# A change to a kernel

A Trainium2 kernel in raw Bass. Each change is traced through the code before it is run; then its result is given, and at the end why.

## The inputs

From the reference program:

~~~python
D_MODEL = 2048
BATCH = 1
SEQ = 256
DEPTH = 1
GLA_W = 3 * D_MODEL // 8
MLSTM_W = 3 * D_MODEL // 8
SGU_W = D_MODEL - GLA_W - MLSTM_W
GLA_HEADS = 4
GLA_DV = GLA_W // GLA_HEADS
GLA_DK = GLA_DV // 2
GLA_GATE_RANK = 16
GLA_GATE_TAU = 16.0
MLSTM_HEADS = 4
MLSTM_DV = MLSTM_W // MLSTM_HEADS
MLSTM_DK = MLSTM_DV // 2
CONV_WIDTH = 4
SGU_GROUPS = 4
SGU_CH = SGU_W // SGU_GROUPS
SGU_BLOCK = 128
REC_CHUNK = 64
D_FF = -(-8 * D_MODEL // 768) * 256
EPS = 1e-6
kernel_name = "hymba_style_gla_mlstm_gmlp_hybrid"
_drawn_inputs = setup_inputs
def setup_inputs(seed: int = 0) -> dict:
    key = jax.random.key(seed)
    ks = jax.random.split(key, 20)
    L, D = DEPTH, D_MODEL
    nrm = lambda k, shape, scale: jax.random.normal(k, shape, jnp.float32) * scale
    p = sum(_proj_sizes())
    gk = GLA_HEADS * GLA_DK
    mk = MLSTM_HEADS * MLSTM_DK
    return {
        "x": nrm(ks[0], (BATCH, SEQ, D), 1.0),
        "norm_mix": 1.0 + nrm(ks[1], (L, D), 0.1),
        "w_in": nrm(ks[2], (L, D, p), D ** -0.5),
        "gla_a2": nrm(ks[3], (L, GLA_GATE_RANK, gk), GLA_GATE_RANK ** -0.5),
        "gla_ab": nrm(ks[4], (L, gk), 0.1),
        "gla_norm": 1.0 + nrm(ks[5], (L, GLA_W), 0.1),
        "ml_conv": nrm(ks[6], (L, CONV_WIDTH, 2 * mk), CONV_WIDTH ** -0.5),
        "ml_ib": nrm(ks[7], (L, MLSTM_HEADS), 0.1),
        "ml_fb": 3.0 + 3.0 * jax.random.uniform(ks[8], (L, MLSTM_HEADS), jnp.float32),
        "ml_norm": 1.0 + nrm(ks[9], (L, MLSTM_W), 0.1),
        "sgu_ln_g": 1.0 + nrm(ks[10], (L, SGU_W), 0.1),
        "sgu_ln_b": nrm(ks[11], (L, SGU_W), 0.1),
        "sgu_w": nrm(ks[12], (L, SGU_GROUPS, SGU_BLOCK, SGU_BLOCK), SGU_BLOCK ** -0.5),
        "sgu_b": 1.0 + nrm(ks[13], (L, SGU_GROUPS, SGU_BLOCK), 0.1),
        "w_out": nrm(ks[14], (L, D, D), D ** -0.5),
        "norm_ffn": 1.0 + nrm(ks[15], (L, D), 0.1),
        "w_gu": nrm(ks[16], (L, D, 2 * D_FF), D ** -0.5),
        "w_down": nrm(ks[17], (L, D_FF, D), D_FF ** -0.5),
        "norm_final": 1.0 + nrm(ks[18], (D,), 0.1),
    }
def setup_inputs(seed=0):
    import zlib
    import numpy as np
    out = dict(_drawn_inputs(seed))
    spreads = {}
    factors = {'gla_ab': 3.929, 'ml_ib': 64.0, 'sgu_ln_b': 2.737}
    for name, (base, spread) in spreads.items():
        noise = np.random.default_rng([zlib.crc32(name.encode()), seed]).standard_normal(out[name].shape)
        drawn = base * np.exp(spread * noise) if base else spread * noise
        out[name] = __import__('jax').numpy.asarray(drawn.astype(out[name].dtype))
    for name, factor in factors.items():
        out[name] = (out[name] * factor).astype(out[name].dtype)
    return out
~~~

## The kernel

This version passes the check below. Parts that the changes do not touch are left out, as marked.

~~~python
from contextlib import ExitStack
import concourse.bass as bass
from concourse import mybir
F32 = mybir.dt.float32
F32R = mybir.dt.float32r
I8 = mybir.dt.int8
ALU = mybir.AluOpType
ACT = mybir.ActivationFunctionType
AX_X = mybir.AxisListType.X
P = 128
D = 2048
T = 256
NB = T // P
H = 4
DV = 192
DK = 96
AW = H * DV
CW = D - 2 * AW
RANK = 16
TAU = 16.0
FF = 5632
EPS = 1e-6
KC = D // P
FC = FF // P
GW = 512
UC = 2
R = 4
GELU_C1 = 0.044715
GELU_C0 = 0.7978845608028654
GQ, GK, GV, GG, GA1 = 0, 384, 768, 1536, 2304
MQ, MK, MV, MO, MI, MF = 2320, 2704, 3088, 3856, 4624, 4628
SU, SV = 4632, 5144
IN_GROUPS = [(GQ, GW, 0), (GW, GW, GW), (2048, 272, 2048), (1024, GW, 1024), (1536, GW, 1536),
             (MQ, GW, MQ), (MQ + GW, GW, MQ + GW), (MO + GW, 264, MO + GW),
             (SV, GW, 0), (SU, GW, MQ), (MQ + 1024, GW, MQ + 1024), (MO, GW, MO)]
TOKW = 4632
UPG = KC // UC
UPD = FC // UC
NG_IN, NG_OUT, NG_FF, NG_DN = len(IN_GROUPS), D // GW, FF // GW, D // GW
U_OUT = NG_IN * UPG
U_FF = U_OUT + NG_OUT * UPG
U_DN = U_FF + NG_FF * 2 * UPG
FF_ORDER = [("gate", 2, 0, 0), ("gate", 3, 1, 1), ("gate", 4, 2, 2), ("gate", 5, 3, 3), ("seven", 0, 4, 4),
            ("gate", 6, 6, 8), ("gate", 7, 7, 9), ("seven", 1, 8, 10)] + [("up", k, 8 + k, 12 + k) for k in range(2, UPG)]
FF_SLOTS = 20
FF_BASE = U_FF + 2 * UPG - FF_SLOTS
FF_SLOT_OF = [-4, -3, -2, -1] + [v + d for kind, _k, _i, v in FF_ORDER for d in ((0, 1) if kind == "seven" else (0,))]
V_DN = FF_BASE + FF_SLOTS * NG_FF
MIX_A, MIX_C, MIX_B = [0, 1, 2], [6, 7], [3, 4, 5]
LEVEL_AT, AT_O_A, AT_OT_A = 38, 70, 82
AT_IF, AT_RAW, AT_AM, AT_MB = 66, 74, 78, 87
CONV_AT = [79, 84, 88, 93]
AT_V, AT_U, AT_LN, AT_MIXED, AT_OT_C = 76, 87, (83, 85), 88, 93
AT_TANH, AT_SC, AT_O_B, AT_OT_B, AT_MO = 95, 96, 99, 103, 100
MIXED_A, MIXED_C, MIXED_B = 6, 10, 16
WARM, WARM_X, WARM_W = 8, 4, 5
X_AHEAD = {0: (0,), 2: (1,), 4: (2, 3)}
LAST = 3
# ... lines 59 to 77 stand in the diff
        for kind, k in groups:
            out.append((kind, half, k, q, v))
            q += 2 if kind in ("pair", "seven") else 1
            v += {"pair": 2, "seven": 4}.get(kind, 1)
    return out, v
DOWN, V_END = down_order()
SLOT_OF = {}
for _kind, _half, _k, _q, _v in DOWN:
    SLOT_OF[_q] = _v
    if _kind in ("pair", "seven"):
# ... lines 88 to 94 stand in the diff
def hybrid_layer(nc, x, norm_mix, w_in, gla_a2, gla_ab, gla_norm, ml_conv, ml_ib, ml_fb, ml_norm,
                 sgu_ln_g, sgu_ln_b, sgu_w, sgu_b, w_out, norm_ffn, w_gu, w_down, norm_final, out):
    ctx = ExitStack()
    with ctx:
        def sb(name, shape, dt=F32, where=None, align=32):
            return (where or ctx).enter_context(nc.sbuf_tensor(name, shape, dt, align_bytes=align))
        sems = {}
        def sem(name):
            if name not in sems:
                sems[name] = ctx.enter_context(nc.semaphore(name))
            return sems[name]
        ident = sb("ident", [P, P])
        cols = sb("cols", [P, 36])
        stat = sb("stat", [P, 96])
        ss_x, ms_x, rs_x = stat[:, 0:2], stat[:, 2:4], stat[:, 4:6]
        ss_h, ms_h, rs_h = stat[:, 6:14], stat[:, 14:16], stat[:, 16:18]
        half_rs_h, half_rs2_h = stat[:, 18:20], stat[:, 20:22]
        ss_f, ms_f, rs_f = stat[:, 22:30], stat[:, 30:32], stat[:, 32:34]
        ss_a, ms_a, rs_a = stat[:, 34:42], stat[:, 42:50], stat[:, 50:58]
        minus_half = stat[:, 58:66]
        bn_c = stat[:, 66:78]
        mv_c = stat[:, 78:82]
        rs_c = stat[:, 82:84]
        tot_h, tot_f = stat[:, 84:86], stat[:, 86:88]
        stat_b = sb("stat_b", [P, 80])
        aT = stat_b[:, 0:8]
        mT = stat_b[:, 8:16]
        maxT = stat_b[:, 16:24]
        em = stat_b[:, 24:32]
        den = stat_b[:, 32:40]
        rden = stat_b[:, 40:48]
        ss_b, ms_b, rs_b, fac_b = stat_b[:, 48:56], stat_b[:, 56:64], stat_b[:, 64:72], stat_b[:, 72:80]
        raw = sb("raw", [P, R, UC * GW], align=1024)
        w_hi = sb("w_hi", [P, R, UC * GW], F32R)
        w_lo = sb("w_lo", [P, R, UC * GW], F32R)
        wide = ExitStack()
        hT_hi = sb("hT_hi", [P, KC, T], F32R, wide)
        hT_lo = sb("hT_lo", [P, KC, T], F32R, wide)
# ... lines 133 to 139 stand in the diff
        ff_sum = sb("ff_sum", [P, 2, UC, GW])
        ff_hi = sb("ff_hi", [P, UC, 4, P], F32R)
        ff_lo = sb("ff_lo", [P, UC, 4, P], F32R)
        x1_kept = nc.dram_tensor("x1_kept", (T, D), F32, kind="Internal").ap()
        early = ExitStack()
        mixT_hi = sb("mixT_hi", [P, KC, T], F32R, early, align=1024)
        mixT_lo = sb("mixT_lo", [P, KC, T], F32R, early, align=1024)
        tok = sb("tok", [P, NB, TOKW], where=early)
        qT = sb("qT", [DK, H, T], where=early)
        kT = sb("kT", [DK, H, T], where=early)
        cum = sb("cum", [DK, H, T], where=early)
        gwork = sb("gwork", [DK, 2080 + H * T], where=early)
        scA = sb("scA", [P, H, T], where=early)
        scB = sb("scB", [P, H, P], where=early)
        levels = sb("levels", [P, 8, P], I8, early)
        gates = sb("gates", [H, 6, T], where=early)
        cols96 = sb("cols96", [DK, 36], where=early)
        ib_fb = sb("ib_fb", [H, 2], where=early)
        a2 = sb("a2", [RANK, H * DK], where=early)
        ga1T = sb("ga1T", [RANK, T], where=early)
        ones = sb("ones", [P, T], where=early)
        mixT_rows = scA[:, 0, :]
        early.close()
        late = ExitStack()
        actT_hi = sb("actT_hi", [P, FC, T], F32R, late, align=1024)
# ... lines 165 to 178 stand in the diff
        rowsN = tok[:, :, :].rearrange("p b n -> p (b n)")[0:KC, 6200:6328]
        rowsA = mixT_rows[0:KC + H, 0:P]
        rowsB = mixT_rows[0:H + 32, P:P + DK]
        x1f = x1[:, :, :].rearrange("p b n -> p (b n)")
        gn_row, mn_row = x1f[:, 0:AW], x1f[:, AW:2 * AW]
        lng_row, lnb_row = x1f[:, 1536:2048], x1f[:, 2048:2560]
        sguw = x1f[:, 2560:3072].rearrange("p (g s) -> p g s", g=H)
        sguT = x1f[:, 3072:3584].rearrange("p (g s) -> p g s", g=H)
        g_dif = gwork[:, 0:H * T]
        g_q = gwork[:, H * T:H * T + H * T // 2]
        g_tmp = gwork[:, H * T:2 * H * T]
# ... lines 190 to 196 stand in the diff
                    (s_hi[:, g0:g1, 3, :], a21(actT_lo, g0, g1), a21(actT_lo32, g0, g1)))
        def gl_u(b):
            return tok[:, b, GG:GG + GW]
        def gl_v(b):
            return tok[:, b, GV:GV + GW]
        mraw = gwork[:, 0:2 * H * PAD].rearrange("p (g t) -> p g t", g=2 * H)
        cumf = cum[:, :, :].rearrange("p h t -> p (h t)")
        qTf = qT[:, :, :].rearrange("p h t -> p (h t)")
        kTf = kT[:, :, :].rearrange("p h t -> p (h t)")
        acc = ctx.enter_context(nc.psum_tensor("acc", [P, 4, GW], F32))
        mx = ctx.enter_context(nc.psum_tensor("mx", [P, 4, GW], F32))
        loaded = [sem(f"w_loaded{s}") for s in range(R)]
        hi_ready, lo_ready, unit_used = sem("w_hi_ready"), sem("w_lo_ready"), sem("unit_used")
        def weights(w, row0, c0, width):
            return w[row0:row0 + UC * P, bass.ds(c0, width)].rearrange("(k p) n -> p k n", p=P)
        block = ctx.enter_context(nc.Block())
        @block.sync
        def _(sp):
            def load(w, u, slot, row0, c0, width, first=False):
                if not first:
                    sp.wait_ge(lo_ready, u - R + 1)
                sp.dma_start(raw[:, slot, 0:UC * width].rearrange("p (k n) -> p k n", k=UC),
                             weights(w, row0, c0, width)).then_inc(loaded[slot], 16)
            sp.dma_start(rowsN[:, :], norm_mix.rearrange("(c p) -> c p", p=P)).then_inc(sem("norm_loaded"), 16)
            for u in range(U_OUT):
                for q in X_AHEAD.get(u, ()):
                    for b in range(NB):
                        sp.dma_start(xin[:, b, q * GW:(q + 1) * GW],
                                     x[b * P:(b + 1) * P, q * GW:(q + 1) * GW]).then_inc(sem(f"x_loaded{b}{q}"), 16)
                c0, width, _at = IN_GROUPS[u // UPG]
                load(w_in, u, u % R, (u % UPG) * UC * P, c0, width, first=u < R)
            u = U_OUT
            for n, k in OUT_ORDER:
                load(w_out, u, u % R, k * UC * P, n * GW, GW)
                u += 1
            for k in range(2 * UPG):
                load(w_gu, U_FF + k, k % R, (k % UPG) * UC * P, FF if k >= UPG else 0, GW)
            def load_ff(j, k, i, up):
                sp.wait_ge(lo_ready, j * FF_SLOTS + (FF_BASE + FF_SLOT_OF[i] + 1))
                sp.dma_start(raw[:, i % R, :].rearrange("p (k n) -> p k n", k=UC),
                             weights(w_gu, k * UC * P, j * GW + (FF if up else 0), GW)).then_inc(loaded[i % R], 16)
            for j in range(1, NG_FF):
                for kind, k, i, _v in FF_ORDER:
                    if kind == "seven":
                        load_ff(j, k, i, False)
                        load_ff(j, k, i + 1, True)
                    else:
                        load_ff(j, k, i, kind == "up")
            def load_down(n, k, q):
                sp.wait_ge(lo_ready, SLOT_OF.get(q - R, V_DN + q - R - U_DN) + 1)
                sp.dma_start(raw[:, q % R, :].rearrange("p (k n) -> p k n", k=UC),
                             weights(w_down, k * UC * P, n * GW, GW)).then_inc(loaded[q % R], 16)
            for kind, half, k, q, _v in DOWN:
                if kind in ("pair", "seven"):
                    load_down(2 * half, k, q)
                    load_down(2 * half + 1, k, q + 1)
                else:
                    load_down(2 * half + (kind == "right"), k, q)
            for b in range(NB):
                for q in range(4):
                    sp.wait_ge(sem(f"y{b}_ready"), q + 1)
                    sp.dma_start(out[b * P:(b + 1) * P, q * GW:(q + 1) * GW],
                                 x1[:, b, q * GW:(q + 1) * GW]).then_inc(sem("y_stored"), 16)
            sp.wait_ge(sem("y_stored"), 16 * 4 * NB)
        @block.gpsimd
        def _(pool):
# ... lines 263 to 270 left out
            link(pool.memset(ident[:, :], 0.0))
            pool.affine_select(out=ident[:, :], in_=ident[:, :], compare_op=ALU.not_equal, fill=1.0, base=0,
# ... lines 273 to 284 left out
                pool.dma_start(dst, src).then_inc(sem("small_loaded"), 16)
# ... lines 286 to 321 left out
            for b in range(NB):
                pool.dma_start(x1[:, b, :], x[b * P:(b + 1) * P, :]).then_inc(sem("x_again"), 16)
# ... lines 324 to 326 left out
            for b in range(NB):
                pool.dma_start(x1_kept[b * P:(b + 1) * P, :], x1[:, b, :]).then_inc(sem("x1_stored"), 16)
# ... lines 329 to 331 left out
            for b in range(NB):
                pool.dma_start(x1[:, b, :], x1_kept[b * P:(b + 1) * P, :]).then_inc(sem("x1_back"), 16)
# ... lines 334 to 338 left out
        def _(act):
            act.wait_ge(sem("ident_ready"), 1)
            act.activation(stat[:, 88:89], ident[:, 0:1], ACT.Copy).then_inc(sem("table_warm"), 1)
# ... lines 342 to 359 left out
                    act.wait_ge(sem("hT_lo_ready"), KC)
# ... lines 361 to 371 left out
            def squares(start, v0, ss, done):
                act.wait_ge(start, 1)
                for b in range(NB):
                    for h in range(H):
                        act.activation(tok[:, b, v0 + h * DV:v0 + (h + 1) * DV],
                                       mx[:, 2 * b + h // 2, (h % 2) * DV:(h % 2 + 1) * DV], ACT.Square,
                                       accum_out=ss[:, b * H + h:b * H + h + 1]).then_inc(done, 1)
            def out_squares(n):
                for b in range(NB):
                    act.wait_ge(sem("residual_added"), 2 * n + b + 1)
                    act.activation(scA[:, 0:2, :].rearrange("p h t -> p (h t)"), x1[:, b, n * GW:(n + 1) * GW],
                                   ACT.Square, accum_out=ss_h[:, b * NG_OUT + n:b * NG_OUT + n + 1])\
# ... lines 384 to 393 left out
                transposed_high(b % 4, 2 * b, hT_hi, lambda c: cols[:, c:c + 1], sem("hT_hi_ready"))
                high(b, b % R, GW, 16 * (b // R + 1), fresh=b < R)
            for u in range(UPG, U_FF):
# ... lines 397 to 400 left out
                if u in (8, 9):
                    b = u - 8
                    act.activation(junk, xin[:, b, :], ACT.Square, accum_out=ss_x[:, b:b + 1])\
# ... lines 404 to 449 left out
                for at, n_in, buf, col, name in ((AT_V, 18, gl_v, 0, "v"), (AT_U, 20, gl_u, MQ, "u")):
                    if u == at:
# ... lines 452 to 455 left out
                        for b in range(NB):
                            act.activation(buf(b), tok[:, b, col:col + GW], ACT.Square)\
# ... lines 458 to 475 left out
                    squares(sem("ml_o"), MV, ss_b, sem("ml_squared"))
                if u == AT_OT_B + 4:
                    for i in range(3):
                        mix_high(5 + i, i, 6 + 2 * i)
                for n in range(NG_OUT - 1):
                    if u == OUT_AT[n]:
                        out_squares(n)
                    if u == OUT_T_AT[n] + 4:
                        out_high(n)
            def gate_tanh(used, gates_read=None):
                act.wait_ge(unit_used, used)
                if gates_read is not None:
                    act.wait_ge(sem("act_ready"), gates_read)
                for b in range(NB):
                    act.activation(gate_s[:, b, :], acc[:, b, :], ACT.Tanh, scale=half_rs_h[:, b:b + 1])\
                       .then_inc(sem("gate_tanh"), 1)
            def act_high(groups, c):
                act.wait_ge(sem("actT_psum"), groups)
                act.activation(actT_hi[:, bass.ds(c, 4), :].rearrange("p c t -> p (c t)"),
                               mx[:, 0:2, :].rearrange("p k n -> p (k n)"), ACT.Copy).then_inc(sem("act_hi"), 1)
            def first_gate_up():
                for k in range(2 * UPG):
                    high(U_FF + k, k % R, GW, 16 * ((U_FF + k) // R + 1))
                    if k == 3:
                        out_squares(NG_OUT - 1)
                    if k == 6:
                        out_high(NG_OUT - 1)
                    if k == 11:
                        act.wait_ge(sem("rs_h2_ready"), 1)
                        gate_tanh(U_FF + UPG)
                act.wait_ge(sem("ff_sums_made"), 4)
                act.activation(ff_hi[:, :, :, :].rearrange("p k s n -> p (k s n)"),
                               ff_sum[:, 1, :, :].rearrange("p k n -> p (k n)"), ACT.Copy).then_inc(sem("ff_hi_ready"), 1)
            def ff_high(j, i, v, c0=0):
                act.wait_ge(loaded[i % R], j * (16 * 2 * UPG // R) + 16 * ((U_FF + i) // R + 1))
                act.wait_ge(unit_used, j * FF_SLOTS + (FF_BASE + v - R + 1))
                act.activation(w_hi[:, v % R, c0:UC * GW], raw[:, i % R, c0:UC * GW], ACT.Copy).then_inc(hi_ready, 1)
            def ff_sum_high(j, d, v, made):
                act.wait_ge(sem("ff_w_sums"), j * 4 + (made - 4))
                act.wait_ge(unit_used, j * FF_SLOTS + (FF_BASE + v - R + 1))
                act.activation(w_hi[:, v % R, :], ff_sum[:, d, :, :].rearrange("p k n -> p (k n)"), ACT.Copy)\
                   .then_inc(hi_ready, 1)
            def gate_up(j):
                for kind, k, i, v in FF_ORDER:
                    if kind == "up" and k == 4:
                        act.wait_ge(unit_used, j * FF_SLOTS + (FF_BASE + 12))
                        act.wait_ge(lo_ready, j * FF_SLOTS + (FF_BASE + 13))
                        act.activation(ff_sum[:, 0, 0, :], mx[:, 2, :], ACT.Copy).then_inc(sem("p1_kept"), 1)
                    ff_high(j, i, v)
                    if kind == "seven":
                        ff_high(j, i + 1, v + 1, GW)
                        ff_sum_high(j, 0, v + 2, 2 * k + 1)
                        ff_sum_high(j, 1, v + 3, 2 * k + 2)
                    if kind == "gate" and k == 5:
                        act_high(j, j * 4 - 4)
                    if kind == "up" and k == 6:
                        act.wait_ge(sem("gate_folded"), j * 2)
                        gate_tanh(j * FF_SLOTS + (FF_BASE + 14), j * 2)
            first_gate_up()
            with act.Fori(1, NG_FF) as j:
                gate_up(j)
# ... lines 537 to 543 stand in the diff
                act.wait_ge(loaded[q % R], 16 * (q // R + 1))
                act.wait_ge(unit_used, v - R + 1)
                act.activation(w_hi[:, v % R, c0:UC * GW], raw[:, q % R, c0:UC * GW], ACT.Copy).then_inc(hi_ready, 1)
            def sum_high(v, src, made):
                act.wait_ge(sem("w_sums"), made)
                act.wait_ge(unit_used, v - R + 1)
                act.activation(w_hi[:, v % R, :], src[:, :, :].rearrange("p k n -> p (k n)"), ACT.Copy).then_inc(hi_ready, 1)
            def summand_high(g0, g1):
                act.wait_ge(unit_used, V_DN)
                act.wait_ge(sem("act_lo"), NG_FF - 1)
                for hi, _lo, s in summands(g0, g1):
                    act.activation(hi, s, ACT.Copy).then_inc(sem("s_hi_ready"), 1)
            sevens = 0
            for i, (kind, half, k, q, v) in enumerate(DOWN):
                down_high(v, q)
                if kind == "pair":
                    down_high(v + 1, q + 1)
                if kind == "seven":
                    sevens += 1
                    down_high(v + 1, q + 1, GW)
                    sum_high(v + 2, gate_s, 2 * sevens - 1)
                    sum_high(v + 3, act_tok, 2 * sevens)
                if i in SPLIT_AT:
                    summand_high(*SPLIT[SPLIT_AT.index(i)])
                if i == 1:
                    act_high(NG_FF, 4 * (NG_FF - 1))
                if i in (FIRST_RIGHT + 1, FIRST_RIGHT + 3):
                    down_squares((i - FIRST_RIGHT) // 2)
            down_squares(2)
            down_squares(NG_DN - 1)
            act.wait_ge(sem("rs_f_ready"), 2)
            for q in range(4):
                y = x1[:, 1, q * GW:(q + 1) * GW]
                if q == NG_DN - 1:
                    act.wait_ge(sem("nf_times"), 2 * NG_DN)
                act.activation(y, y, ACT.Copy, scale=rs_f[:, 1:2]).then_inc(sem("y1_ready"), 1)
        @block.vector
        def _(dve):
            chain = [0]
            def step(ins):
                chain[0] += 1
                ins.then_inc(sem("dve_chain"), 1)
            def settle():
                dve.wait_ge(sem("dve_chain"), chain[0])
            def low(u, slot, width):
                dve.wait_ge(hi_ready, u + 1)
                dve.tensor_tensor(w_lo[:, slot, 0:UC * width], raw[:, slot, 0:UC * width],
                                  w_hi[:, slot, 0:UC * width].bitcast(F32), ALU.subtract).then_inc(lo_ready, 1)
            def transposed_low(bank, c, hi, lo, scale, done):
                for i in range(2):
                    dve.scalar_tensor_tensor(out=lo[:, c + i, :], in0=mx[:, bank, i * T:(i + 1) * T], scalar=scale(c + i),
                                             in1=hi[:, c + i, :].bitcast(F32), op0=ALU.mult, op1=ALU.subtract)\
                       .then_inc(done, 1)
            def mix_low(batch, bank, c):
                dve.wait_ge(sem("mix_hi"), 2 * (batch + 1))
                transposed_low(bank, c, mixT_hi, mixT_lo, lambda _c: 0.5, sem("mix_lo"))
            dve.wait_ge(sem("colsT_psum"), 1)
            dve.tensor_copy(cols[:, 0:KC], acc[:, 2, 0:KC]).then_inc(sem("cols_ready"), 1)
            for b in range(KC // 2):
                dve.wait_ge(sem("hT_hi_ready"), 2 * (b + 1))
                transposed_low(b % 4, 2 * b, hT_hi, hT_lo, lambda c: cols[:, c:c + 1], sem("hT_lo_ready"))
# ... lines 605 to 660 left out
            def out_add(n):
                dve.wait_ge(unit_used, OUT_DONE[n])
                dve.wait_ge(sem("x_again"), 16 * NB)
                for b in range(NB):
                    dst = x1[:, b, n * GW:(n + 1) * GW]
# ... lines 666 to 671 left out
            for u in range(UPG, U_FF):
# ... lines 673 to 710 left out
                    dve.wait_ge(sem("small_loaded"), 16 * 7)
# ... lines 712 to 755 left out
                if u in CONV_AT:
                    dve.wait_ge(sem("ml_q_raw"), 1)
                    dve.wait_ge(sem("ml_k_raw"), 1)
                    pair = [(c, (qT if c < H else kT)[:, c % H, :]) for c in (2 * CONV_AT.index(u), 2 * CONV_AT.index(u) + 1)]
                    for c, dst in pair:
                        step(dve.tensor_scalar(dst, mraw[:, c, 0:T], cols96[:, H + c:H + c + 1], None, ALU.mult))
                    for tap in range(1, 4):
                        for c, dst in pair:
# ... lines 764 to 877 left out
            def gated(tanhs):
                for b in range(NB):
                    dve.wait_ge(sem("gate_tanh"), tanhs + b + 1)
                    dve.scalar_tensor_tensor(out=gate_s[:, b, :], in0=gate_s[:, b, :], scalar=1.0, in1=acc[:, b, :],
                                             op0=ALU.add, op1=ALU.mult).then_inc(sem("gate_used"), 1)
            def up_part(b):
                return up_s[:, b, :]
            def activate_folded(groups, used):
                for b in range(NB):
                    if b == 0:
                        dve.wait_ge(sem("up_block0"), groups)
                        dve.wait_ge(sem("up_folded"), groups * 2)
# ... lines 890 to 892 left out
                    if b == 0:
                        dve.wait_ge(sem("gate_used"), groups * 2 + 2)
                        dve.wait_ge(sem("actT_psum"), groups)
                    dve.wait_ge(sem("up_whole"), groups * 2 + (b - 1))
                    dve.scalar_tensor_tensor(out=act_tok[:, b, :], in0=up_part(b), scalar=half_rs2_h[:, b:b + 1],
                                             in1=gate_s[:, b, :], op0=ALU.mult, op1=ALU.mult)\
                       .then_inc(sem("act_ready"), 1)
            def activate(used, gates_done):
                dve.wait_ge(unit_used, used)
                dve.wait_ge(sem("gate_used"), gates_done)
                for b in range(NB):
                    dve.scalar_tensor_tensor(out=act_tok[:, b, :], in0=acc[:, 2 + b, :], scalar=half_rs2_h[:, b:b + 1],
                                             in1=gate_s[:, b, :], op0=ALU.mult, op1=ALU.mult)\
                       .then_inc(sem("act_ready"), 1)
            def act_low(groups, c, summed=False):
                dve.wait_ge(sem("act_hi"), groups)
                d = bass.ds(c, 4)
                dve.tensor_tensor(actT_lo[:, d, :].rearrange("p c t -> p (c t)"), mx[:, 0:2, :].rearrange("p k n -> p (k n)"),
                                  actT_hi[:, d, :].rearrange("p c t -> p (c t)").bitcast(F32), ALU.subtract)\
                   .then_inc(sem("act_lo_made" if summed else "act_lo"), 1)
            def act_sums(j, g):
                a11, a12_, a21_, a22_ = (mx[:, 0, c * P:(c + 1) * P] for c in (0, 2, 1, 3))
                s1, s3 = (s_32[:, g, i, :].rearrange("p g n -> p (g n)") for i in range(2))
# ... lines 916 to 975 left out
            def ff_sum_low(j, d, v):
                dve.wait_ge(hi_ready, j * FF_SLOTS + (FF_BASE + v + 1))
                dve.tensor_tensor(w_lo[:, v % R, :], ff_sum[:, d, :, :].rearrange("p k n -> p (k n)"),
                                  w_hi[:, v % R, :].bitcast(F32), ALU.subtract).then_inc(lo_ready, 1)
            def ff_weight_sums(j, i, k, opening=False):
                a = i % R
                for slot in range(2):
                    dve.wait_ge(loaded[a + slot], j * (16 * 2 * UPG // R) + 16 * ((U_FF + i) // R + 1))
                if k == 1:
                    dve.wait_ge(lo_ready, j * FF_SLOTS + (FF_BASE + 8))
                elif opening:
                    dve.wait_ge(sem("ff_lo_ready"), 1)
                else:
                    dve.wait_ge(sem("gate_folded"), j * 2 - 2)
                    dve.wait_ge(sem("up_folded"), j * 2 - 2)
                dve.tensor_tensor(ff_sum[:, 0, :, :], raw[:, a + 1, :].rearrange("p (k n) -> p k n", k=UC),
                                  raw[:, a:a + 2, 0:GW], ALU.subtract).then_inc(sem("ff_w_sums"), 1)
                dve.wait_ge(sem("ff_w_sums"), j * 4 + (2 * k - 3))
                dve.tensor_tensor(ff_sum[:, 1, 0, :], raw[:, a + 1, GW:2 * GW], ff_sum[:, 0, 0, :], ALU.subtract)\
                   .then_inc(sem("ff_t2"), 1)
                dve.wait_ge(sem("ff_t2"), j * 2 + (k - 1))
                dve.tensor_tensor(ff_sum[:, 1, 1, :], raw[:, a, GW:2 * GW], ff_sum[:, 1, 0, :], ALU.subtract)\
                   .then_inc(sem("ff_w_sums"), 1)
            p1, t6, t7 = (ff_sum[:, i // 2, i % 2, :] for i in range(3))
            def fold_gate(j):
                dve.wait_ge(unit_used, j * FF_SLOTS + (FF_BASE + 14))
                dve.wait_ge(sem("p1_kept"), j)
                dve.tensor_tensor(t6, mx[:, 3, :], p1, ALU.add).then_inc(sem("t6_made"), 1)
                dve.tensor_tensor(acc[:, 0, :], acc[:, 0, :], p1, ALU.add).then_inc(sem("gate_folded"), 1)
                dve.wait_ge(sem("t6_made"), j)
                dve.tensor_tensor(t7, mx[:, 1, :], t6, ALU.add).then_inc(sem("t7_made"), 1)
                dve.wait_ge(sem("t7_made"), j)
                dve.tensor_tensor(acc[:, 1, :], acc[:, 1, :], t7, ALU.add).then_inc(sem("gate_folded"), 1)
            def fold_up(j):
                dve.wait_ge(sem("act_ready"), j * 2)
                dve.tensor_tensor(up_part(0), mx[:, 0, :], t6, ALU.add).then_inc(sem("up_folded"), 1)
                dve.tensor_tensor(up_part(1), mx[:, 0, :], t7, ALU.add).then_inc(sem("up_folded"), 1)
            def gate_up(j, opening=False, summed=True):
                for kind, k, i, v in FF_ORDER:
                    if kind == "seven":
                        ff_weight_sums(j, i, k, opening)
                    ff_low(j, i, v)
                    if kind == "seven":
                        ff_low(j, i + 1, v + 1, GW)
                        ff_sum_low(j, 0, v + 2)
                        ff_sum_low(j, 1, v + 3)
                    if kind == "gate" and k == 4:
                        if opening:
                            activate(FF_SLOTS + FF_BASE, 2)
                        else:
                            activate_folded(j - 1, j * FF_SLOTS + FF_BASE)
                    if kind == "gate" and k == 5:
                        act_low(j, j * 4 - 4, summed)
                        if summed:
                            act_sums(j, bass.ds(j - 1, 1))
                    if kind == "up":
                        if k == 5:
                            fold_gate(j)
                        if k == 6:
                            fold_up(j)
                        if k == 7:
# ... lines 1037 to 1045 stand in the diff
                else:
                    dve.wait_ge(unit_used, used)
                dst = x1[:, b, n * GW:(n + 1) * GW]
                dve.tensor_tensor(dst, acc[:, 2 * (n % 2) + b, :], dst, ALU.add).then_inc(sem("residual_added"), 1)
            def norm_row(n, b):
                dve.wait_ge(sem("f_squared"), 2 * n + b + 1)
                dve.wait_ge(sem("nf_loaded"), 16)
                y = x1[:, b, n * GW:(n + 1) * GW]
                dve.tensor_tensor(y, y, nf_row[:, n * GW:(n + 1) * GW], ALU.mult).then_inc(sem("nf_times"), 1)
            def down_low(v, q, c0=0):
                dve.wait_ge(hi_ready, v + 1)
                dve.tensor_tensor(w_lo[:, v % R, c0:UC * GW], raw[:, q % R, c0:UC * GW],
                                  w_hi[:, v % R, c0:UC * GW].bitcast(F32), ALU.subtract).then_inc(lo_ready, 1)
            def sum_low(v, src):
                dve.wait_ge(hi_ready, v + 1)
                dve.tensor_tensor(w_lo[:, v % R, :], src[:, :, :].rearrange("p k n -> p (k n)"),
                                  w_hi[:, v % R, :].bitcast(F32), ALU.subtract).then_inc(lo_ready, 1)
            def weight_sums(q, made, earlier):
                a = q % R
                if earlier is None:
                    dve.wait_ge(sem("act_ready"), 2 * NG_FF)
                else:
                    dve.wait_ge(lo_ready, earlier + 4)
                dve.wait_ge(loaded[a], 16 * (q // R + 1))
                dve.wait_ge(loaded[a + 1], 16 * (q // R + 1))
                dve.tensor_tensor(gate_s[:, :, :], raw[:, a + 1, :].rearrange("p (k n) -> p k n", k=UC),
                                  raw[:, a:a + 2, 0:GW], ALU.subtract).then_inc(sem("w_sums"), 1)
                dve.wait_ge(sem("actT_psum"), NG_FF)
                dve.wait_ge(sem("w_sums"), made - 1)
                step(dve.tensor_tensor(act_tok[:, 0, :], raw[:, a + 1, GW:2 * GW], gate_s[:, 0, :], ALU.subtract))
                settle()
                dve.tensor_tensor(act_tok[:, 1, :], raw[:, a, GW:2 * GW], act_tok[:, 0, :], ALU.subtract)\
                   .then_inc(sem("w_sums"), 1)
            def summand_low(batch):
                for i, (hi, lo, s) in enumerate(summands(*SPLIT[batch])):
                    dve.wait_ge(sem("s_hi_ready"), 3 * batch + i + 1)
                    dve.tensor_tensor(lo, s, hi.bitcast(F32), ALU.subtract).then_inc(sem("s_lo_ready"), 1)
            def folded_parts(half):
                x = [[x1[:, b, (2 * half + i) * GW:(2 * half + i + 1) * GW] for i in range(2)] for b in range(NB)]
                return x, gate_s[:, 0, :], gate_s[:, 1, :]
            def fold_banks(half, used):
                p1, p5, p6, p7 = (mx[:, i, :] for i in range(4))
                x, t6, t7 = folded_parts(half)
                dve.wait_ge(unit_used, used)
                dve.wait_ge(sem("x1_back"), 16 * NB)
                step(dve.tensor_copy(t6, p6))
                step(dve.tensor_tensor(x[0][0], p1, x[0][0], ALU.add))
                step(dve.tensor_tensor(x[0][1], p5, x[0][1], ALU.add))
                step(dve.tensor_tensor(x[1][1], p5, x[1][1], ALU.add))
                settle()
                step(dve.tensor_tensor(t6, p1, t6, ALU.add))
                settle()
                dve.tensor_tensor(t7, p7, t6, ALU.add).then_inc(sem("folded"), 1)
            def fold_sums(half):
                x, t6, t7 = folded_parts(half)
                dve.wait_ge(sem("folded"), half + 1)
                step(dve.tensor_tensor(x[0][1], x[0][1], t6, ALU.add))
                step(dve.tensor_tensor(x[1][0], x[1][0], t7, ALU.add))
                step(dve.tensor_tensor(x[1][1], x[1][1], t7, ALU.add))
                settle()
            sevens, earlier = 0, None
            for i, (kind, half, k, q, v) in enumerate(DOWN):
# ... lines 1108 to 1113 left out
                if kind == "pair":
# ... lines 1115 to 1117 left out
                if kind == "seven":
# ... lines 1119 to 1122 left out
                    sum_low(v + 2, gate_s)
# ... lines 1124 to 1126 left out
                    sum_low(v + 3, act_tok)
# ... lines 1128 to 1143 left out
            for b in range(NB):
# ... lines 1145 to 1149 left out
                if b == 0:
                    dve.wait_ge(sem("nf_times"), 2 * NG_DN - 1)
                    dve.wait_ge(sem("rs_f_ready"), 1)
                    for q in range(4):
                        y = x1[:, 0, q * GW:(q + 1) * GW]
                        dve.tensor_scalar(y, y, rs_f[:, 0:1], None, ALU.mult).then_inc(sem("y0_ready"), 1)
        @block.tensor
        def _(pe):
            def transpose(dst, src, n):
                return pe.transpose(dst, src, ident[0:n, 0:n])
# ... lines 1160 to 1168 left out
            def unit(u, slot, *rest):
                pe.wait_ge(lo_ready, u + 1)
                for b in range(NB):
                    ins = unit_block(b, slot, *rest)
# ... lines 1173 to 1187 left out
                    pe.wait_ge(sem("hT_lo_ready"), 2 * (b - 3))
# ... lines 1189 to 1195 left out
            def keep_warm(n):
                for _ in range(n):
                    pe.matmul(acc[:, 3, 0:P], ident[:, :], ident[:, :], start=True, stop=True)
# ... lines 1199 to 1238 left out
            def x1_transposed(n):
# ... lines 1240 to 1244 left out
                for i in range(4):
                    for b in range(NB):
                        c = 4 * n + i
                        ins = transpose(mx[:, (n % 2) * 2 + i // 2, (i % 2) * T + b * P:(i % 2) * T + (b + 1) * P],
                                        x1[:, b, c * P:(c + 1) * P], P)
# ... lines 1250 to 1254 left out
                        pe.wait_ge(sem("hT_lo_ready"), UC * (k + 1))
# ... lines 1256 to 1276 left out
                    pe.wait_ge(sem("hT_lo_ready"), KC)
# ... lines 1278 to 1300 left out
                    pe.wait_ge(sem("small_loaded"), 16 * 7)
# ... lines 1302 to 1389 left out
            def act_transposed(ready, banks_read=None):
# ... lines 1391 to 1393 left out
                for i in range(4):
                    for b in range(NB):
                        ins = transpose(mx[:, i // 2, (i % 2) * T + b * P:(i % 2) * T + (b + 1) * P],
                                        act_tok[:, b, i * P:(i + 1) * P], P)
# ... lines 1398 to 1444 left out
            def gate_up(j, opening=False):
                for kind, k, _i, v in FF_ORDER:
                    if v == 0:
                        pe.wait_ge(sem("gate_used"), j * 2)
                    if kind == "seven":
                        if opening and k == 0:
                            pe.wait_ge(sem("ff_lo_ready"), 1)
                        ff_seven(j, k, v)
                    else:
                        ff_unit(j, k, v, kind == "up")
                    if v == 0:
                        act_transposed(j * 2, None if opening else j - 1)
            first_gate_up()
            gate_up(1, True)
            with pe.Fori(2, NG_FF) as j:
                gate_up(j)
            opened = set()
# ... lines 1462 to 1468 left out
            def down_unit(v, k, half, right, last):
                pe.wait_ge(lo_ready, v + 1)
                for b in range(NB):
                    for i in range(UC):
                        a = [t[:, UC * k + i, b * P:(b + 1) * P] for t in (actT_hi, actT_lo)]
# ... lines 1474 to 1476 left out
            def down_seven(v, k, half, last, first):
                g = k // 2
                s1, s3 = ((s_hi[:, g, i, :], s_lo[:, g, i, :]) for i in range(2))
                s2, s4 = ((s_hi[:, g, 2 + i, :], t[:, 4 * g, P:2 * P]) for i, t in enumerate((actT_hi, actT_lo)))
                a11, a12_, a22_ = ((actT_hi[:, c, tb], actT_lo[:, c, tb])
# ... lines 1482 to 1489 left out
                pe.wait_ge(sem("s_lo_ready"), 3 * (1 + [g < g1 for _g0, g1 in SPLIT].index(True)))
# ... lines 1491 to 1506 left out
            for i, (kind, half, k, q, v) in enumerate(DOWN):
                final = kind in ("left", "right") and k == UPD - 1
                if kind == "seven":
                    down_seven(v, k, half, i == LAST_SEVEN[half], i in (2, FIRST_RIGHT))
                if kind in ("pair", "left"):
                    if half == 0 and k >= UPD - 2:
                        pe.wait_ge(sem("act_lo"), NG_FF)
                    down_unit(v, k, half, 0, final)
                if kind == "pair":
# ... lines 1516 to 1524 left out
            for b in range(NB):
                for k in range(UPD - LAST, UPD):
                    v = V_END - UPD + k
                    if b == 0:
                        pe.wait_ge(lo_ready, v + 1)
                    ins = unit_block(b, v % R, GW, actT_hi, actT_lo, UC * k, 2, False, k == UPD - 1)
# ... lines 1531 to 1536 left out
def kernel(**inputs):
# ... lines 1538 to 1542 left out
    for name in _INS:
# ... lines 1544 to 1547 left out
        args.append(nc.dram_tensor(f"in_{name}", a.shape, mybir.dt.from_np(a.dtype), kind="ExternalInput").ap())
# ... lines 1549 to 1552 left out
~~~

## The check

Each version is built for the chip and then run in the instruction-level simulator with its race detector on. The run must end, and the outputs must be finite and agree with the reference within bounds. A version can fail by a data race, a semaphore race, a deadlock, NaN or inf, wrong values, a read of memory that it has not written, or a refusal by the build. The simulator fills memory that was never written with NaN and refuses most reads of bytes that still belong to an earlier tile.

## Change 1, to the kernel above

~~~diff
--- before.py
+++ after.py
@@ -59,19 +59,20 @@
 OUT_ORDER = [(n, k) for n in (0, 1) for k in MIX_A + MIX_C] + [(n, k) for n in (0, 1) for k in MIX_B] \
     + [(n, k) for n in (2, 3) for k in range(UPG)]
 OUT_DONE = [U_OUT + max(i for i, (m, _k) in enumerate(OUT_ORDER) if m == n) + 1 for n in range(NG_OUT)]
-SUMMED = 9
+SUMMED = (9, 10)
+ADJACENT = (None, 5)
 def down_order():
     out, q, v = [], U_DN, V_DN
     odd = [1, 3, 5, 7, 9, 11, 13, 15, 17, 19]
     for half in range(2):
         lead = odd[:2] if half == 0 else []
-        between = odd[len(lead):len(lead) + SUMMED - 1]
-        rest = sorted(set(range(UPD)) - set(range(0, 2 * SUMMED, 2)) - set(lead) - set(between))
+        between = odd[len(lead):len(lead) + 8]
+        rest = sorted(set(range(UPD)) - set(range(0, 2 * SUMMED[half], 2)) - set(lead) - set(between))
         groups = [("pair", k) for k in lead]
-        for i in range(SUMMED):
+        for i in range(SUMMED[half]):
             groups.append(("seven", 2 * i))
-            if i < SUMMED - 1:
-                groups.append(("pair", between[i]))
+            if i != ADJACENT[half] and between:
+                groups.append(("pair", between.pop(0)))
         alone = (2, LAST)[half]
         groups += [("pair", k) for k in rest[:-alone]]
         groups += [("left", k) for k in rest[-alone:]] + [("right", k) for k in rest[-alone:]]
@@ -88,7 +89,7 @@
         SLOT_OF[_q + 1] = _v + 1
 LAST_SEVEN = [max(i for i, d in enumerate(DOWN) if d[0] == "seven" and d[1] == h) for h in range(2)]
 FIRST_RIGHT = [i for i, d in enumerate(DOWN) if d[1] == 1][0]
-SPLIT = [(0, 5), (5, 7), (7, SUMMED)]
+SPLIT = [(0, 5), (5, 7), (7, SUMMED[1])]
 SPLIT_AT = [1, 5, 9]
 OUT_AT = [112, 116, 123]
 OUT_T_AT = [111, 115, 122]
@@ -133,7 +134,7 @@
         wide.close()
         s_hi = sb("s_hi", [P, 10, 4, P], F32R)
         nf_row = sb("nf_row", [P, D])
-        junk_f = sb("junk_f", [P, 2 * GW])
+        junk_f = sb("junk_f", [P, GW])
         resid = ExitStack()
         x1 = sb("x1", [P, NB, D], where=resid)
         resid.close()
@@ -165,14 +166,14 @@
         actT_lo = sb("actT_lo", [P, FC, T], F32R, late, align=1024)
         gate_s = sb("gate_s", [P, NB, GW], where=late)
         act_tok = sb("act_tok", [P, NB, GW], where=late)
-        s_lo = sb("s_lo", [P, SUMMED, 2, P], F32R, late, align=512)
+        s_lo = sb("s_lo", [P, SUMMED[1], 2, P], F32R, late, align=512)
         up_s = sb("up_s", [P, NB, GW], where=late)
         late.close()
         plain = ExitStack()
         actT_hi32 = sb("actT_hi32", [P, FC, T], F32, plain, align=1024)
         actT_lo32 = sb("actT_lo32", [P, FC, T], F32, plain, align=1024)
         sb("plain_gap", [P, 2 * NB, GW], F32, plain)
-        s_32 = sb("s_32", [P, SUMMED, 2, P], F32, plain, align=512)
+        s_32 = sb("s_32", [P, SUMMED[1], 2, P], F32, plain, align=512)
         plain.close()
         xin = tok[:, :, :].rearrange("p b n -> p (b n)")[:, 0:NB * D].rearrange("p (b n) -> p b n", b=NB)
         junk = tok[:, :, :].rearrange("p b n -> p (b n)")[:, NB * D:NB * D + D]
@@ -190,7 +191,7 @@
         g_k = gwork[:, 2080:2080 + H * T]
         PAD = T + 4
         def a21(t, g0, g1):
-            return t[:, 0:4 * SUMMED, :].rearrange("p (g c) t -> p g c t", c=4)[:, g0:g1, 0, P:2 * P]
+            return t[:, 0:4 * SUMMED[1], :].rearrange("p (g c) t -> p g c t", c=4)[:, g0:g1, 0, P:2 * P]
         def summands(g0, g1):
             return ((s_hi[:, g0:g1, 0:2, :], s_lo[:, g0:g1, :, :], s_32[:, g0:g1, :, :]),
                     (s_hi[:, g0:g1, 2, :], a21(actT_hi, g0, g1), a21(actT_hi32, g0, g1)),
@@ -537,7 +538,7 @@
             def down_squares(n):
                 for b in range(NB):
                     act.wait_ge(sem("residual_added"), 2 * NG_OUT + 2 * n + b + 1)
-                    act.activation(junk_f[:, 0:GW], x1[:, b, n * GW:(n + 1) * GW], ACT.Square,
+                    act.activation(junk_f[:, :], x1[:, b, n * GW:(n + 1) * GW], ACT.Square,
                                    accum_out=ss_f[:, b * NG_DN + n:b * NG_DN + n + 1]).then_inc(sem("f_squared"), 1)
                     act.wait_ge(sem("f_squared"), 2 * n + b + 1)
             def down_high(v, q, c0=0):
@@ -1037,9 +1038,8 @@
                             gated(j * 2)
             first_gate_up()
             gate_up(1, True)
-            with dve.Fori(2, SUMMED + 1) as j:
+            with dve.Fori(2, SUMMED[1] + 1) as j:
                 gate_up(j)
-            gate_up(SUMMED + 1, summed=False)
             def down_add(n, b, used):
                 if n == NG_DN - 1 and b == 0:
                     dve.wait_ge(sem("last_block0"), 1)
~~~

### Trace

1. The hunks, in order.
 - Constants and `down_order`: `SUMMED` becomes (9, 10) and `ADJACENT` is (None, 5). This alters the order of pairs and sevens, and with it `q`, `v`, `SLOT_OF`, `V_END`.
 - `SPLIT`: the last range becomes (7, 10).
 - `junk_f`: from 4096 to 2048 bytes per partition. Every allocation after it moves.
 - `s_lo`, `s_32`: from 9 to 10 groups (9216 to 10240 bytes). `up_s` behind `s_lo` moves.
 - `a21`: the view now covers 40 chunks.
 - `down_squares`: writes `junk_f[:, :]`.
 - DVE loop: `Fori(2, 11)`, and the separate `gate_up(10, summed=False)` is removed.

2. DOWN order, half 0. `lead` = [1, 3] and `between` = [5, 7, ..., 19]. Sevens are k = 0, 2, ..., 16, with a pair after each of the first eight. `rest` = {18, 20, 21}, so pair 18 follows, then left and right of 20 and 21. This is the old order. There are 2 + 9 + 8 = 19 entries before pair 18, so it is entry 19.

3. DOWN order, half 1. `between` = [1, 3, ..., 15]. Sevens are k = 0..18, and i = 5 has no pair behind it. The eight pairs follow i = 0, 1, 2, 3, 4, 6, 7, 8, and i = 9 finds the list empty. `rest` = {17, 19, 20, 21}: pair 17, then left and right of 19, 20, 21. Every k from 0 to 21 occurs once, and `LAST` = 3 still matches the final block.

4. DVE loop. Formerly j = 1..9 were summed and j = 10 was plain; now j = 1..10 are all summed, with g = j - 1 = 0..9. For j = 10 the plain `act_low` incremented `act_lo`; it now increments `act_lo_made`. Does `summand_high`'s wait `act_lo >= 10` still complete? In the old version nine summed trips and one plain trip met it, so the left-out part of `act_sums` must supply one `act_lo` per summed trip. Ten trips then give 10. No trip is lost: 2..10 covers the removed call.

5. Bounds. `s_hi` already has 10 groups; `s_lo`, `s_32` and `a21` now have 10, and 40 chunks lie inside FC = 44. `s_32` must lie on `s_lo`: in front of each are two arrays of 45056 bytes and 8192 bytes (`gate_s` + `act_tok`, or `plain_gap`). They stay aligned.

6. Space and addresses, in bytes. `ident` 0..512, `cols` to 656, `stat` 672..1056, `stat_b` to 1376, `raw` (align 1024) 2048..18432, `w_hi` to 34816, `w_lo` to 51200. `hT_hi` is 51200..67584 and `hT_lo` 67584..83968. After `wide.close()` the bytes are reused: `s_hi` 20480 to 71680, `nf_row` 8192 to 79872, `junk_f` formerly 4096 to 83968. That end was exactly the end of `hT_lo`, so `x1` started just behind it.

7. With `junk_f` at 2048 bytes it ends at 81920, and `x1` takes 81920..98304. The late region is 90112 + 8192 + 10240 + 4096 = 112640 and ends at 210944, under 208 KiB = 212992. The early region is about 111600 bytes and also fits. The build has no space reason to refuse.

8. But does anything use the first 2048 bytes of `x1` while `hT_lo` is live? These bytes, 81920..83968, are `hT_lo[:, 14:16, :]`, two chunks of 1024 bytes. They are also `x1f[:, 0:512]`, and `gn_row = x1f[:, 0:AW]` lies there. `gn_row` holds the GLA norm row, which serves the A output's gate at u = 46 and 50.

9. `hT_lo` is needed as the stationary side for all w_in units, up to U_OUT = 12 * 8 = 96. Unit k = 7 of each group reads chunks 14 and 15, the last at u = 95. So both tensors must be valid over the same span, and no schedule can serve both.

10. Is the access ordered? The DVE begins with `dve.wait_ge(sem("colsT_psum"), 1)`, then for each b waits `hT_hi_ready` and writes `hT_lo[:, c + i, :]`; at b = 7 that is chunks 14 and 15. No printed wait there names `small_loaded`. The Pool queue loads the small inputs with `.then_inc(sem("small_loaded"), 16)`; the destination list is left out, but the row must arrive by DMA before its use at u = 46. The Trainium skill's DMA page says that only a completion semaphore orders a DMA with later work. The first printed DVE wait on `small_loaded` (count 16 * 7) is inside the unit loop, after the `hT_lo` writes. A load issued early is thus unordered with the DVE write; one issued later would need to wait for PE reads that go on to u = 95, which contradicts its use at u = 46. A race detector should see it on either placement.

11. Remaining place: pair 18 in half 0. Group 9 is now summed, and `summand_low(2)` writes `lo = a21(actT_hi, 7, 10)`, which includes `actT_hi[:, 36, P:2P]`; likewise `actT_lo`. Its high half is issued at entry 9. Entry 19 is `down_unit` with k = 18, and i = 0, b = 1 reads `t[:, 36, P:2P]` of both. That block should be the original A21 but holds low parts of sums. The half-0 products of 128 contraction rows for tokens 128..255 go wrong, finite. PE waits `s_lo_ready` 9 for g = 7 before this, so it is ordered, a value fault and not a race.

12. `down_squares` writes 512 columns into a 512-column `junk_f`, legal. Other uses of `junk_f` would be in left-out lines; none is printed.

13. Ranking: the overlap of `gn_row` with `hT_lo` chunks 14 and 15 occurs in the first phase and cannot be avoided by timing. The chunk 36 fault comes in the down projection and would give wrong values by itself. The forecast is that the race detector reports the `x1` / `hT_lo` overlap first. Wrong values is the next candidate, should the left-out waits order those accesses.

Verdict before the run: it fails with a data race (chance of passing: 2 in 100).

### Result

The version failed with a data race.

~~~text
RaceCondition: Single-core race (core 0)
WRITE(hT_lo) without proper synchronization with prior op WRITE(x1) that updates small_loaded to 64, but this WRITE only waited on small_loaded >= 0. The prior op is SDMA packets on SWDGE queue 0 (qPoolDynamic) engines 0,1,2,3,4,5,6,7,8,9,10,11,12,13,14,15 (#8 on engine 0).
Prior Instruction I-876 :  PL DMACopy out=[dt.float32@x1_set:[[4096, 128], [1, 768]]] in=[dt.float32@in_gla_norm_set:[[0, 128], [1, 768]]] queue=qPoolDynamic mode=Copy oob_is_err=True cce_op=AluOpType.bypass single_packet=False ant_dge_precooked=False  update:S[small_loaded]+=16
Current Instruction I-2246 : DVE TensorScalarPtr wait:S[hT_hi_ready]>=16 out=[dt.float32r@hT_lo_set+3584:[[4096, 128], [1, 256]]] in=[dt.float32@mx_set+1536:[[2048, 128], [1, 256]], dt.float32@cols_set+14:[[36, 128], [1, 1]], dt.float32@hT_hi_set+3584:[[4096, 128], [1, 256]]] op0=AluOpType.mult reverse0=False op1=AluOpType.subtract reverse1=False apply_transpose=False is_tensor_scalar_addr=False is_scalar_tensor_tensor=True is_tensor_tensor_scan=False negate_second_output=False  update:S[hT_lo_ready]++1
~~~

## Trying a fix

Steps 7 to 10 found it: the `gla_norm` DMA into `x1` (`small_loaded` 64) meets the DVE write of `hT_lo` +3584, chunk 14. A repair can start `x1` at 83968, behind `hT_lo`. Step 11's overwritten chunk 36 needs group 9 as a seven in half 0.

~~~diff
--- before.py
+++ after.py
@@ -60,6 +60,6 @@
     + [(n, k) for n in (2, 3) for k in range(UPG)]
 OUT_DONE = [U_OUT + max(i for i, (m, _k) in enumerate(OUT_ORDER) if m == n) + 1 for n in range(NG_OUT)]
-SUMMED = (9, 10)
-ADJACENT = (None, 5)
+SUMMED = (10, 10)
+ADJACENT = ((5, 8), (5,))
 def down_order():
     out, q, v = [], U_DN, V_DN
@@ -72,5 +72,5 @@
         for i in range(SUMMED[half]):
             groups.append(("seven", 2 * i))
-            if i != ADJACENT[half] and between:
+            if i not in ADJACENT[half] and between:
                 groups.append(("pair", between.pop(0)))
         alone = (2, LAST)[half]
@@ -135,5 +135,5 @@
         s_hi = sb("s_hi", [P, 10, 4, P], F32R)
         nf_row = sb("nf_row", [P, D])
-        junk_f = sb("junk_f", [P, GW])
+        junk_f = sb("junk_f", [P, 2 * GW])
         resid = ExitStack()
         x1 = sb("x1", [P, NB, D], where=resid)
@@ -539,5 +539,5 @@
                 for b in range(NB):
                     act.wait_ge(sem("residual_added"), 2 * NG_OUT + 2 * n + b + 1)
-                    act.activation(junk_f[:, :], x1[:, b, n * GW:(n + 1) * GW], ACT.Square,
+                    act.activation(junk_f[:, 0:GW], x1[:, b, n * GW:(n + 1) * GW], ACT.Square,
                                    accum_out=ss_f[:, b * NG_DN + n:b * NG_DN + n + 1]).then_inc(sem("f_squared"), 1)
                     act.wait_ge(sem("f_squared"), 2 * n + b + 1)
~~~

`x1` again starts at 83968, the end of `hT_lo`. The late region then ends at 100352 + 112640 = 212992, exactly 208 KiB, so a slightly lower limit would refuse it. Half 0 takes k = 18 as a seven, uses each k once, and keeps its last seven at entry 18, a pair at 19 and `FIRST_RIGHT` at 24. Left-out lines around adjacent sevens and rounding remain risks, but passing is likelier than not. Chance of passing: 74 in 100.

The patched version was refused by the build.

~~~text
AssertionError: ran out of SBUF while allocating tensor up_s (dt.float32[128, 2, 512]); need 4096B, have 4064B (base=225280, top=229344)
  line 1550, in kernel: hybrid_layer(nc, *args, out)
  line 170, in hybrid_layer: up_s = sb("up_s", [P, NB, GW], where=late)
  line 101, in sb: return (where or ctx).enter_context(nc.sbuf_tensor(name, shape, dt, align_bytes=align))
~~~

### A second try, on top of the first

The run shows that the first try's cause was not tested: its patch fell short on space, before any race check. The allocator's base 225280 and top 229344 leave 4064 bytes for `up_s`, which needs 4096. With the 16384 bytes of scratch taken off, the top is 212960, and `up_s` would end at 212992, 32 bytes too far: the wider `junk_f` and the tenth group of `s_lo` together cost that. `x1` must not move down onto `hT_lo` again; the late region can shrink. Chunks 40 to 43 of `actT_hi` are 4096 bytes, written only by `act_high(NG_FF, 4 * (NG_FF - 1))`, which waits `actT_psum` 11; the last `up_part` read increments `act_ready` before those transposes, likely by their left-out wait. `up_s` can be a plain view of these bytes, which ends the region at 208896.

~~~diff
--- before.py
+++ after.py
@@ -168,5 +168,4 @@
         act_tok = sb("act_tok", [P, NB, GW], where=late)
         s_lo = sb("s_lo", [P, SUMMED[1], 2, P], F32R, late, align=512)
-        up_s = sb("up_s", [P, NB, GW], where=late)
         late.close()
         plain = ExitStack()
@@ -176,4 +175,5 @@
         s_32 = sb("s_32", [P, SUMMED[1], 2, P], F32, plain, align=512)
         plain.close()
+        up_s = actT_hi32[:, FC - 4:FC, :].rearrange("p (b c) t -> p b (c t)", b=NB)
         xin = tok[:, :, :].rearrange("p b n -> p (b n)")[:, 0:NB * D].rearrange("p (b n) -> p b n", b=NB)
         junk = tok[:, :, :].rearrange("p b n -> p (b n)")[:, NB * D:NB * D + D]
~~~

Late now ends at 208896 and early at 211968, both under 212960. Groups 0 to 9 and `a21` touch chunks 0 to 39 only, so the view meets just the last `act_high` and `act_low`, both after its last read. Writing plain fp32 under `actT_hi` already happens in `act_sums`. The race cure and the chunk 36 cure are still untested, and left-out lines around adjacent sevens could bring a deadlock or wrong values. Chance of passing: 70 in 100.

The patched version passed the check.

The run confirms, on the simulator and not on a chip, that `x1` behind `hT_lo` ends the race and that the layout fits. It cures the fault, giving up the smaller `junk_f` and the nine sevens in half 0. "The view meets just the last `act_high` and `act_low`" is false: `down_unit` reads those chunks for k = 20 and 21. The wait before the transposes was guessed. No run tested the chunk 36 hunk alone.

## Why change 1 failed

The rule that decides the case: permanent tensors laid after `wide.close()` reuse the bytes of `hT_hi` and `hT_lo`, so they must span all of them before `x1` is placed, because the `gla_norm` row is loaded into `x1` with no order to the writes of `hT_lo`. The layout comes from the code, the unordered pair of writes from the message. Before the change the 4096 bytes of `junk_f` filled the rest of the span exactly, though the printed lines write only its first half.

A chip is harmed: the skill's DMA page gives only the completion semaphore as order, and either write destroys the other's data.

The trace in hindsight. The forecast of a data race was right. Steps 6 to 8 decided it by the byte map, and step 10 found the missing wait. The limit in step 7 is 32 bytes too high: the refused build puts it at 212960, which 210944 still meets.

Step 4's `act_lo` count, the use of `gn_row` and the `hT_lo` reads in step 9 rest on left-out lines. The first result settles that the row load is not ordered with the `hT_lo` write.

Step 11's fault, pair 18 of half 0 reading overwritten chunk 36 for tokens 128 to 255, was not shown by any run. The patched version lacks it: with `SUMMED = (10, 10)`, k = 18 is a seven in both halves.

To carry over. When a scratch buffer is shrunk in a layout where closed stacks let permanent tensors overlay earlier ones, add up the bytes and check that the next tensor still starts behind the end of the tensor that was overlaid. If it does not, each write to the shared bytes must be ordered after the last use of the data that it overwrites.
